# A change to a kernel

A Trainium2 kernel in Tile. Each change is traced through the code before it is run; then its result is given, and at the end why.

## The inputs

From the reference program:

~~~python
D_MODEL = 2048
BATCH = 1
SEQ = 256
DEPTH = 1
GRID_W = 64
WIN_H = 8
WIN_W = 16
Q_BLOCK = 128
HEAD_DIM = 128
NA_WIDTH = D_MODEL // 2
NA_HEADS = NA_WIDTH // HEAD_DIM
SSM_WIDTH = D_MODEL // 4
SSM_CH = 16
SSM_GROUPS = SSM_WIDTH // SSM_CH
SSM_STATE = 64
MEM_WIDTH = D_MODEL // 4
MEM_HEADS = 4
MEM_HEAD_DIM = MEM_WIDTH // MEM_HEADS
N_MEM = 256
MIX_WIDTH = NA_WIDTH + SSM_WIDTH + MEM_WIDTH
IN_WIDTH = 3 * NA_WIDTH + SSM_WIDTH + MEM_WIDTH
D_FF = 4 * D_MODEL
EPS = 1e-6
DT_MIN = 1e-3
DT_MAX = 1e-1
LAM_RE_MAX = -1e-4
kernel_name = "hybrid_natten_s5_memory_block"
_first_inputs = setup_inputs
_narrow_inputs = setup_inputs
~~~

The reference program's inputs, by name, type and shape:

~~~text
x: float32 [1, 256, 2048]
mem: float32 [1, 256, 2048]
norm_mix_pre: float32 [1, 2048]
w_in: float32 [1, 2048, 4096]
na_rpb: float32 [1, 8, 15, 31]
ssm_lam_re: float32 [1, 2, 32, 64]
ssm_lam_im: float32 [1, 2, 32, 64]
ssm_log_dt: float32 [1, 2, 32]
ssm_b_re: float32 [1, 2, 32, 64, 16]
ssm_b_im: float32 [1, 2, 32, 64, 16]
ssm_c_re: float32 [1, 2, 32, 16, 64]
ssm_c_im: float32 [1, 2, 32, 16, 64]
ssm_d: float32 [1, 32, 16]
w_glu: float32 [1, 512, 512]
b_glu: float32 [1, 512]
mem_norm: float32 [1, 2048]
w_mem_kv: float32 [1, 2048, 1024]
out_norm_na: float32 [1, 1024]
out_norm_ssm: float32 [1, 512]
out_norm_mem: float32 [1, 512]
w_out: float32 [1, 2048, 2048]
norm_mix_post: float32 [1, 2048]
norm_mlp_pre: float32 [1, 2048]
w_ff1: float32 [1, 2048, 8192]
w_ff2: float32 [1, 8192, 2048]
norm_mlp_post: float32 [1, 2048]
~~~

## The kernel

This version passes the check below. Parts that the changes do not touch are left out, as marked.

~~~python
import math
from contextlib import ExitStack
import numpy as np
import concourse.bass as bass
import concourse.tile as tile
from concourse import mybir
from concourse._compat import with_exitstack
from concourse.masks import make_identity
F32 = mybir.dt.float32
F32R = mybir.dt.float32r
I32 = mybir.dt.int32
AF = mybir.ActivationFunctionType
ALU = mybir.AluOpType
AX = mybir.AxisListType
PSUM = bass.MemoryType.PSUM
S = 256
D = 2048
KT = D // 128
DFF = 4 * D
GRID_W = 64
WIN_H = 8
WIN_W = 16
NAH = 8
MEMH = 4
EPS = 1e-6
LAM_RE_MAX = -1e-4
SCALE = 128 ** -0.5
MASKED = -3.0e38
CH = 8
G1 = 14
HALF = DFF // 2 // 128
GLU_AT = 4
V_PRE, V_MEM, V_NA, V_SSM, V_MO, V_POST, V_MLP, V_BGLU, V_D, NV = 0, 16, 32, 40, 44, 48, 64, 80, 84, 88
def plan():
    p = []
    def k_outer(m, cols, rows=KT):
        for k in range(rows):
            p.extend((m, k, c) for c in cols)
    def out_outer(m, cols, ks):
        for c in cols:
            p.extend((m, k, c) for k in ks)
# ... lines 42 to 68 left out
def stream(mats):
    p = plan()
    out = np.empty((len(p) // CH, 128, CH, 128), np.float32)
    flat = {n: w.reshape(w.shape[0] // 128, 128, w.shape[1] // 128, 128) for n, w in mats.items()}
    for i, (m, k, c) in enumerate(p):
        out[i // CH, :, i % CH, :] = flat[m][k, :, c, :]
    return out.reshape(len(p) // CH, 128, CH * 128)
@with_exitstack
def hybrid_kernel(ctx: ExitStack, tc: tile.TileContext, A: dict, out: bass.AP, dbg=None):
    nc = tc.nc
    ctx.enter_context(tc.manual_schedule())
    mult, add, sub = ALU.mult, ALU.add, ALU.subtract
    V, G, ACT, PE = nc.vector, nc.gpsimd, nc.scalar, nc.tensor
    const = ctx.enter_context(tc.tile_pool(name="const", bufs=1))
    wpool = ctx.enter_context(tc.tile_pool(name="wpool", bufs=3))
    small = ctx.enter_context(tc.tile_pool(name="small", bufs=4))
    ps = ctx.enter_context(tc.tile_pool(name="ps", bufs=1, space=PSUM))
    def acc():
        return ps.tile([128, 512], F32, name="acc", tag="acc", bufs=4)
    def att():
        return ps.tile([128, 512], F32, name="att", tag="att", bufs=2)
    def big():
        return ps.tile([128, 1024], F32, name="big", tag="big", bufs=1)
    def tt(eng, o, a, b, op):
        eng.tensor_tensor(o, a, b, op=op)
    def stt(o, a, s, b, op0, op1):
        V.scalar_tensor_tensor(o, a, s, b, op0=op0, op1=op1)
    def ts(o, a, s1, op0, s2=None, op1=None, eng=None):
        if op1 is None:
            (eng or V).tensor_scalar(o, a, s1, None, op0=op0)
        else:
            (eng or V).tensor_scalar(o, a, s1, s2, op0=op0, op1=op1)
    def act(o, i, f=AF.Copy, **kw):
        ACT.activation(o, i, f, **kw)
    def split(h, l, src, g):
        act(h, src, AF.Copy, scale=g)
        stt(l, src, g, h.bitcast(F32), mult, sub)
    vecs = const.tile([128, NV], F32, name="vecs")
    ACT.dma_start(vecs, A["vecs"])
    lam = const.tile([128, 3, 32], F32, name="lam")
    ACT.dma_start(lam, A["lam"])
    ident = const.tile([128, 128], F32, name="ident")
    make_identity(nc, ident)
    ones = const.tile([128, 2], F32, name="ones")
    G.memset(ones, 1.0)
    def col(base, i=0):
        return vecs[:, base + i:base + i + 1]
    tasks = []
    room = [0.0, 0.0]
    TICK, CAP = 2600.0, 5000.0
    def dv(n, k=1):
        return k * (100 + 1.04 * n)
    def pl(n, k=1):
        return k * (130 + 2.25 * n)
    def spawn(gen, pri=1):
        i = sum(1 for t in tasks if t[0] <= pri)
        tasks.insert(i, (pri, gen))
        return gen
    def live(gen):
        return any(t[1] is gen for t in tasks)
    def step(gen):
        try:
            c = next(gen) or ()
            d, p, e = (tuple(c) + (0, 0, 0))[:3]
            room[0] += e - d
            room[1] += e - p
        except StopIteration:
            tasks[:] = [t for t in tasks if t[1] is not gen]
    def tick(d, p):
        room[0] = min(room[0] + TICK - d, CAP)
        room[1] = min(room[1] + TICK - p, CAP)
        for _, g in list(tasks):
            if room[0] <= 0 or room[1] <= 0:
                break
            step(g)
    def drain(g):
        while live(g):
            for _, t in list(tasks):
                step(t)
    def wait_for(g):
        while live(g):
            yield ()
    wsrc = A["w"]
    NCHUNK = wsrc.shape[0]
    AHEAD, PREF = 2, 3
    before_dma, before_conv = {}, {}
    pool_share = [False]
    on_pool = {}
# ... lines 157 to 159 left out
        cur, pos = -1, CH
        nd = nv = 0
    def w_dma(upto):
        while W.nd <= min(upto, NCHUNK - 1):
            c = W.nd
            for f in before_dma.pop(c, ()):
                f()
            W.raw[c] = wpool.tile([128, CH * 128], F32, name="wraw", tag="wraw", bufs=3)
            nc.sync.dma_start(W.raw[c], wsrc[c])
            W.nd += 1
    def w_conv(upto):
        while W.nv <= min(upto, NCHUNK - 1):
            c = W.nv
            w_dma(c)
            for f in before_conv.pop(c, ()):
                f()
            h = wpool.tile([128, CH * 128], F32R, name="wh", tag="wh", bufs=3)
            l = wpool.tile([128, CH * 128], F32R, name="wl", tag="wl", bufs=3)
            r = W.raw.pop(c)
            n = CH * 128
            cuts = [0, 256, n] if c == 0 else [0, n]
            on_pool[c] = pool_share[0] and room[1] > 2300.0 and room[0] < 3000.0
            for a, b in zip(cuts, cuts[1:]):
                act(h[:, a:b], r[:, a:b])
                tt(G if on_pool[c] else V, l[:, a:b], r[:, a:b], h[:, a:b].bitcast(F32), sub)
            W.con[c] = (h, l)
            W.nv += 1
            w_dma(c + PREF)
    def take(n):
        if W.pos == CH:
            if W.cur >= 0:
                del W.con[W.cur]
            W.cur += 1
            W.pos = 0
            w_conv(W.cur + AHEAD)
            if W.cur > 0:
                tick(0.0 if on_pool.get(W.cur + AHEAD) else 1200.0, 2400.0 if on_pool.get(W.cur + AHEAD) else 0.0)
        h, l = W.con[W.cur]
        a, b = W.pos * 128, (W.pos + n) * 128
        W.pos += n
        return h[:, a:b], l[:, a:b]
    def mm3(o, wh, wl, xh, xl, start, stop):
        PE.matmul(o, wh, xh, start=start, stop=False, skip_group_check=True)
        PE.matmul(o, wh, xl, start=False, stop=False, skip_group_check=True)
        PE.matmul(o, wl, xh, start=False, stop=stop, skip_group_check=True)
    def mm_tok(o, fh, fl, wh, wl, start, stop):
        PE.matmul(o, fh, wh, start=start, stop=False, skip_group_check=True)
        PE.matmul(o, fh, wl, start=False, stop=False, skip_group_check=True)
        PE.matmul(o, fl, wh, start=False, stop=stop, skip_group_check=True)
    def rms(srcs, inv, name, bank=att, bcast=True):
        p = bank()
        for t in range(2):
            for i, s in enumerate(srcs):
                PE.matmul(p[:, t:t + 1], s[:, t * 128:(t + 1) * 128], ones[:, 0:1], start=(i == 0),
                          stop=(i == len(srcs) - 1), skip_group_check=True)
        v = small.tile([128, 2], F32, name="rv", tag="rv")
        ts(v, p[:, 0:2], inv, mult, EPS, add)
        r = const.tile([128, 2], F32, name="rs_" + name)
        rsqrt(r, v)
        yield 2200, 0, 400
        if not bcast:
            return r, None
        yield ()
        b = const.tile([128, 256], F32, name="rb_" + name, tag="rb", bufs=3)
        for t in range(2):
            PE.matmul(p[:, 256 + t * 128:256 + (t + 1) * 128], r[:, t:t + 1].to_broadcast([128, 128]), ident,
                      start=True, stop=True, skip_group_check=True)
        act(b, p[:, 256:512])
        yield 0, 0, 400
        return r, b
    def run(g):
        while True:
            try:
                next(g)
            except StopIteration as e:
                return e.value
    def rsqrt(r, v):
        h = small.tile([128, 2], I32, name="rh", tag="rh")
        y = small.tile([128, 2], F32, name="ry", tag="ry")
        t = small.tile([128, 2], F32, name="rt", tag="rt")
        ts(h, v.bitcast(I32), 1, ALU.logical_shift_right)
        ts(y.bitcast(I32), h, -1.0, mult, 1597463007.0, add)
        for i in range(4):
            tt(V, t, y, y, mult)
            tt(V, t, t, v, mult)
            ts(t, t, -0.5, mult, 1.5, add)
            tt(V, r if i == 3 else y, y, t, mult)
    A1 = ExitStack()
    A2 = ExitStack()
    a1 = A1.enter_context(tc.tile_pool(name="a1", bufs=1, side="left"))
    a2 = A2.enter_context(tc.tile_pool(name="a2", bufs=1, side="right"))
    xH = a1.tile([128, KT, 256], F32R, name="xH", tag="x16", bufs=2)
    xL = a1.tile([128, KT, 256], F32R, name="xL", tag="x16", bufs=2)
    xst, mst = {}, {}
    sums = {}
    def stage_in(store, src, k0, k1):
        q = k0 // 4
        if q not in store:
            store[q] = a1.tile([128, 4, 256], F32, name="xst", tag="xst", bufs=2)
        nc.sync.dma_start(store[q][:, k0 - 4 * q:k1 - 4 * q, :], src[:, k0:k1, :])
    def sumsq(name, src, eng=None, **kw):
        if name not in sums:
            sums[name] = a1.tile([128, 256], F32, name="sum_" + name, tag="sums", bufs=2)
            act(sums[name], src, AF.Square, **kw)
            return
        q = a1.tile([128, 256], F32, name="sq", tag="sq", bufs=2)
        act(q, src, AF.Square, **kw)
        tt(G, sums[name], sums[name], q, add)
    def x_prep(k):
        src = xst[k // 4][:, k % 4, :]
        split(xH[:, k, :], xL[:, k, :], src, col(V_PRE, k))
        sumsq("x", src)
    memS = {}
    def m_prep(k):
        src = mst[k // 4][:, k % 4, :]
        m = a1.tile([128, 2, 256], F32R, name="memS", tag="asb", bufs=4)
        memS[k] = m
        split(m[:, 0, :], m[:, 1, :], src, col(V_MEM, k))
        sumsq("m", src)
    for k0, k1 in ((0, 1), (1, 2), (2, 4), (4, 8), (8, 12), (12, 16)):
        before_dma.setdefault(k0, []).append(lambda k0=k0, k1=k1: stage_in(xst, A["xT"], k0, k1))
    for k0 in range(0, 16, 4):
# ... lines 282 to 286 left out
    def t32(name):
        return const.tile([128, 32], F32, name=name)
    lr, th, r2, lbr, lbi, cfr, cfi = (t32(n) for n in ("lr", "th", "r2", "lbr", "lbi", "cfr", "cfi"))
    pw = const.tile([128, 7, 2, 32], F32, name="pw")
    def s32(name):
        return small.tile([128, 32], F32, name=name, tag=name, bufs=1)
    def exp32(o, x):
        t, n, r, p = s32("et"), s32("en"), s32("er"), s32("ep")
        ni = small.tile([128, 32], I32, name="eni", tag="eni", bufs=1)
# ... lines 296 to 306 left out
    def lam_task():
        LR, LI, LD = lam[:, 0, :], lam[:, 1, :], lam[:, 2, :]
# ... lines 309 to 388 left out
    def idx(ut, d):
        return slice(ut * 8 + d * 4, ut * 8 + d * 4 + 4)
    bpad, cpad = {}, {}
    def load_b(ut):
        bpad[ut] = a2.tile([128, 2, 2, 4, 32], F32, name="bpad", tag="bpad", bufs=1)
        nc.sync.dma_start(bpad[ut], A["b"][:, ut])
    def load_c(ut):
        cpad[ut] = a2.tile([128, 2, 2, 4, 32], F32, name="cpad", tag="cpad", bufs=1)
        nc.sync.dma_start(cpad[ut], A["c"][:, ut])
    W1, W1T, CC, TAB, HH = {}, {}, {}, {}, {}
    TABOK, units = set(), []
    def bc4(x, d, ut):
        return x[:, idx(ut, d)][:, :, None].to_broadcast([128, 4, 32])
    def prep_b(ut):
        load_b(ut)
        w = W1[ut] = a2.tile([128, 2, 2, 4, 64], F32, name="W1", tag="W1", bufs=1)
        b = bpad[ut]
        for d in range(2):
            ob = w[:, d, :, :, 32:64] if d == 0 else w[:, d, :, :, 0:32]
            ol = w[:, d, :, :, 0:32] if d == 0 else w[:, d, :, :, 32:64]
            t = a2.tile([128, 2, 4, 32], F32, name="pt", tag="pt", bufs=1)
            for (o, s, r_, i_) in ((ob, b[:, d], cfr, cfi), (ol, ob, lbr, lbi)):
                tt(V, t, s, bc4(i_, d, ut)[:, None].to_broadcast([128, 2, 4, 32]), mult)
                tt(V, o, s, bc4(r_, d, ut)[:, None].to_broadcast([128, 2, 4, 32]), mult)
                tt(V, o[:, 0], o[:, 0], t[:, 1], sub)
                tt(V, o[:, 1], o[:, 1], t[:, 0], add)
                yield 2 * dv(256) + 2 * dv(128),
        yield ()
        wt = W1T[ut] = a2.tile([128, 2, 2, 2, 128], F32, name="W1T", tag="W1T", bufs=2)
        for d in range(2):
            p = att()
            for c in range(2):
                for h in range(2):
                    PE.transpose(p[:, (2 * c + h) * 128:(2 * c + h + 1) * 128],
                                 w[:, d, c, 2 * h:2 * h + 2, :].rearrange("p a b -> p (a b)"), ident)
            act(wt[:, d].rearrange("p a b c -> p (a b c)"), p)
            yield 0, 0, 440
    def prep_c(ut):
        load_c(ut)
        c = cpad[ut]
        cc = CC[ut] = a2.tile([128, 2, 2, 2, 4, 32], F32, name="CC", tag="CC", bufs=1)
        for d in range(2):
            C, L = cc[:, d, 0], cc[:, d, 1]
            G.tensor_copy(C[:, 0], c[:, d, 0])
            ts(C[:, 1], c[:, d, 1], -1.0, mult, 0.0, add, eng=G)
            t = a2.tile([128, 2, 4, 32], F32, name="pt2", tag="pt2", bufs=1)
            tt(G, t, C, bc4(lbi, d, ut)[:, None].to_broadcast([128, 2, 4, 32]), mult)
            tt(G, L, C, bc4(lbr, d, ut)[:, None].to_broadcast([128, 2, 4, 32]), mult)
            tt(G, L[:, 0], L[:, 0], t[:, 1], add)
            tt(G, L[:, 1], L[:, 1], t[:, 0], sub)
            yield 0, 1000 + 2 * pl(256) + 2 * pl(128)
    BD = const.tile([128, 2, 128], F32, name="BD")
    G.memset(BD, 0.0)
    def k0(ut):
        p = att()
        w, cc = W1[ut], CC[ut]
        for d in range(2):
            for q in range(4):
                b = (32, 64) if d == 0 else (0, 32)
                for c in range(2):
                    PE.matmul(p[32 * q:32 * q + 32, d * 32:d * 32 + 32], w[:, d, c, q, b[0]:b[1]],
                              cc[:, d, 0, c, q, :], start=(c == 0), stop=(c == 1), skip_group_check=True,
                              tile_position=(0, 32 * q))
        for q in range(4):
            r = slice(32 * q, 32 * q + 32)
            act(BD[r, :, r], p[r, 0:64].rearrange("p (a b) -> p a b", a=2))
        stt(BD, ident[:, None, :].to_broadcast([128, 2, 128]), col(V_D, ut), BD, mult, add)
    def table(ut, d):
        T = TAB[ut, d] = a2.tile([128, 2, 4, 128], F32, name="tab", tag="tab", bufs=2)
        t = a2.tile([128, 2, 4, 64], F32, name="tabt", tag="tabt", bufs=1)
        G.memset(T[:, 0, :, 0:1], 1.0)
        G.memset(T[:, 1, :, 0:1], 0.0)
        for l in range(7):
            k = 1 << l
            def p(c):
                return pw[:, l, c, idx(ut, d)][:, None, :, None].to_broadcast([128, 2, 4, k])
            E, O = T[:, :, :, 0:k], T[:, :, :, k:2 * k]
            tt(G, t[:, :, :, 0:k], E, p(1), mult)
            tt(G, O, E, p(0), mult)
            tt(G, O[:, 0], O[:, 0], t[:, 1, :, 0:k], sub)
            tt(G, O[:, 1], O[:, 1], t[:, 0, :, 0:k], add)
            if l in (3, 4, 5):
                yield 0, {3: 2800, 4: 1200, 5: 2200}[l]
        yield 0, 4100
        TABOK.add((ut, d))
    uT = a2.tile([128, 4, 256], F32, name="uT")
    U2 = a2.tile([128, 8, 128], F32, name="U2")
    def unit(ut, d):
        X = big()
        X5 = X.rearrange("p (h c s m) -> p h c s m", h=2, c=2, s=2)
        for c in range(2):
            for q in range(4):
                h = 64 * (q % 2)
                PE.matmul(X5[:, q % 2, c, q // 2, :], W1T[ut][h:h + 64, d, c, q // 2, :], U2[h:h + 64, 2 * ut + q // 2, :],
                          start=True, stop=True, skip_group_check=True)
        T = TAB[ut, d]
        AB = a2.tile([128, 2, 2, 512], F32, name="AB", tag="AB", bufs=2)
        a, b = AB[:, 0], AB[:, 1]
        a4 = a.rearrange("p c (q m) -> p c q m", q=4)
        b4 = b.rearrange("p c (q m) -> p c q m", q=4)
        for c in range(2):
            Xc = X5[:, :, c].rearrange("p h s m -> p s h m")
            tt(V, a4[:, c].rearrange("p (s h) m -> p s h m", s=2), Xc,
               T[:, 0].rearrange("p (s h) m -> p s h m", s=2), mult)
            tt(V, b4[:, c].rearrange("p (s h) m -> p s h m", s=2), Xc,
               T[:, 1].rearrange("p (s h) m -> p s h m", s=2), mult)
        yield dv(512, 4), 0, 1750
        tt(V, a[:, 0], a[:, 0], b[:, 1], add if d == 0 else sub)
        tt(V, a[:, 1], a[:, 1], b[:, 0], sub if d == 0 else add)
        yield dv(512, 2),
        for q in range(4):
            i = ut * 8 + d * 4 + q
            for c in range(2):
                z = a[:, c, q * 128:(q + 1) * 128]
                if d:
                    z = z[:, ::-1]
                V.tensor_tensor_scan(z, r2[:, i:i + 1].to_broadcast([128, 128]), z, 0.0, op0=mult, op1=add)
            if q == 1:
                yield dv(130, 4),
        yield dv(130, 4),
        Hd = HH[ut, d] = a2.tile([128, 2, 4, 128], F32, name="H", tag="H", bufs=2)
        tt(V, Hd, a4, T[:, 0][:, None].to_broadcast([128, 2, 4, 128]), mult)
        tt(G, b4, a4, T[:, 1][:, None].to_broadcast([128, 2, 4, 128]), mult)
        units.append(1)
        yield dv(1024), pl(1024)
        tt(G, Hd[:, 0], Hd[:, 0], b4[:, 1], sub if d == 0 else add)
        tt(G, Hd[:, 1], Hd[:, 1], b4[:, 0], add if d == 0 else sub)
        yield 0, pl(512, 2)
    yg = a2.tile([128, 4, 256], F32, name="yg")
    yHL = {}
    def ssm_out(ut):
        p = att()
        for i in range(2):
            PE.matmul(p[:, i * 128:(i + 1) * 128], BD[:, i, :], uT[:, ut, i * 128:(i + 1) * 128], start=(i == 0),
                      stop=False, skip_group_check=True)
        for i in range(2):
            for d in range(2):
                lam_c = (d == 0) == (i == 0)
                for c in range(2):
                    for q in range(4):
                        o0, h0, n = (0, 0, 128) if not lam_c else (1, 0, 127) if d == 0 else (0, 1, 127)
                        PE.matmul(p[32 * q:32 * q + 32, i * 128 + o0:i * 128 + o0 + n],
                                  CC[ut][:, d, 1 if lam_c else 0, c, q, :], HH[ut, d][:, c, q, h0:h0 + n],
                                  start=False, stop=(d == 1 and c == 1), skip_group_check=True,
                                  tile_position=(0, 32 * q))
        y = a2.tile([128, 256], F32, name="gy", tag="gy", bufs=1)
        t = a2.tile([128, 256], F32, name="gt", tag="gt", bufs=1)
        act(y, p[:, 0:256])
        act(t, p[:, 0:256], AF.Square)
        yield 0, 0, 2500
        ts(t, t, 0.044715, mult, 1.0, add, eng=G)
        tt(G, t, t, y, mult)
        act(t, t, AF.Tanh, scale=math.sqrt(2.0 / math.pi))
        yield 0, pl(256, 2)
        stt(yg[:, ut, :], t, 1.0, y, add, mult)
        if dbg:
            dbg(f"y{ut}", y)
        yield dv(256),
    ssm_done = []
    def tab_task():
        for n in range(8):
            while n - len(units) >= 2:
                yield ()
            yield from table(n // 2, n % 2)
    def ssm_task():
        yield from prep_b(0)
        while not ssm_done:
            yield ()
        for ut in range(4):
            yield from prep_c(ut)
            for d in range(2):
                while (ut, d) not in TABOK:
                    yield ()
                yield from unit(ut, d)
                if d == 0:
                    k0(ut)
                    yield 500, 0, 600
            nx = prep_b(ut + 1) if ut < 3 else iter(((), ()))
            for c in (next(nx), next(nx)):
                yield c
            yield from ssm_out(ut)
            yield from nx
        yield from ssm_fin()
    def ssm_fin():
        yHL["H"] = a2.tile([128, 4, 256], F32R, name="yH", tag="AB", bufs=2)
        yHL["L"] = a2.tile([128, 4, 256], F32R, name="yL", tag="AB", bufs=2)
        half = const.tile([128, 1], F32, name="half")
        V.memset(half, 0.5)
        for ut in range(4):
            split(yHL["H"][:, ut, :], yHL["L"][:, ut, :], yg[:, ut, :], half)
            yield dv(256),
    def att_task(qk, vt, bias, hl, name, gcol):
        q, k = qk[:, 0, :], qk[:, 1, :]
        yield ()
        p = att()
        for t in range(2):
            PE.matmul(p[:, t * 256:(t + 1) * 256], q[:, t * 128:(t + 1) * 128], k, start=True, stop=True,
                      skip_group_check=True)
        P = a1.tile([128, 2, 256], F32, name="P", tag="asb", bufs=4)
        Pf = P.rearrange("p a b -> p (a b)")
        if bias is None:
            ts(Pf, p, -SCALE, mult)
        else:
            stt(Pf, p, -SCALE, bias.rearrange("p a b -> p (a b)"), mult, sub)
        mn = small.tile([128, 2], F32, name="mn", tag="mn")
        sm = small.tile([128, 2], F32, name="sm", tag="sm")
        V.tensor_reduce(mn, P, axis=AX.X, op=ALU.min)
        for t in range(2):
            act(P[:, t, :], P[:, t, :], AF.Exp, bias=mn[:, t:t + 1], scale=-1.0, accum_out=sm[:, t:t + 1])
        V.reciprocal(sm, sm)
        for t in range(2):
            ts(P[:, t, :], P[:, t, :], sm[:, t:t + 1], mult)
        yield 2 * dv(512) + 700, 0, 860
        yield ()
        p = att()
        for kt in range(2):
            for t in range(2):
                PE.transpose(p[:, kt * 256 + t * 128:kt * 256 + (t + 1) * 128], P[:, t, kt * 128:(kt + 1) * 128],
                             ident)
        PT = a1.tile([128, 2, 256], F32, name="PT", tag="asb", bufs=4)
        act(PT.rearrange("p a b -> p (a b)"), p)
        yield 0, 0, 440
        p = att()
        for kt in range(2):
            PE.matmul(p[:, 0:256], vt[:, kt, :], PT[:, kt, :], start=(kt == 0), stop=(kt == 1),
                      skip_group_check=True)
        if gcol is None:
            act(hl, p[:, 0:256])
        else:
            split(hl[0], hl[1], p[:, 0:256], gcol)
        sumsq(name, p[:, 0:256])
        yield dv(256) if gcol is not None else 0, pl(256), 860
    def first():
        yield from lam_task()
        spawn(tab_task(), 8)
        yield from ssm_task()
    st = spawn(first(), 9)
    st_rx = {}
    def rx_task():
        yield ()
        st_rx["t"], st_rx["b"] = yield from rms([sums["x"]], 1.0 / D, "x", acc)
    pu = big()
    pq = [att(), att()]
    def g0out(o):
        return pu[:, o * 256:(o + 1) * 256] if o < 4 else pq[(o - 4) // 2][:, (o % 2) * 256:(o % 2) * 256 + 256]
    for k in range(KT):
        if k == 14:
            rx = spawn(rx_task(), pri=1)
        for o in range(8):
            wh, wl = take(1)
            mm3(g0out(o), wh, wl, xH[:, k, :], xL[:, k, :], start=(k == 0 and o % 2 == 0), stop=(k == KT - 1))
    qkm = a1.tile([128, MEMH, 2, 256], F32, name="qkm")
    drain(rx)
    def g0_evac():
        b = st_rx["b"]
        tt(V, uT, pu.rearrange("p (a b) -> p a b", a=4), b[:, None, :].to_broadcast([128, 4, 256]), mult)
        for j in range(2):
            tt(V, qkm[:, 2 * j:2 * j + 2, 0, :], pq[j].rearrange("p (a b) -> p a b", a=2),
               b[:, None, :].to_broadcast([128, 2, 256]), mult)
        yield dv(1024) + dv(512, 2),
        for q in range(4):
            for i in range(2):
# ... lines 651 to 663 left out
    def rm_task():
        yield ()
        st_rx["mt"], st_rx["mb"] = yield from rms([sums["m"]], 1.0 / D, "m")
    pk = [acc(), acc()]
    pv = [acc(), acc()]
    def mem_k(k):
        for o in range(4):
            wh, wl = take(1)
            m = memS[k]
            mm3(pk[o // 2][:, (o % 2) * 256:(o % 2) * 256 + 256], wh, wl, m[:, 0, :], m[:, 1, :],
                start=(k == 0 and o % 2 == 0), stop=(k == KT - 1))
    def mem_v(k):
        wh, wl = take(4)
        m = memS[k]
        for t in range(2):
            s = slice(t * 128, (t + 1) * 128)
            mm_tok(pv[t], m[:, 0, s], m[:, 1, s], wh, wl, start=(k == 0), stop=(k == KT - 1))
# ... lines 681 to 692 left out
    mixm = a1.tile([128, 2, MEMH, 256], F32R, name="mixm")
    yna = a1.tile([128, NAH, 256], F32, name="yna")
    rsX, rbX = st_rx["t"], st_rx["b"]
    memt = []
    vm = a1.tile([128, 2, 512], F32, name="v", tag="v", bufs=2)
# ... lines 698 to 702 left out
    def mem_task():
        for h in range(MEMH):
            yield from att_task(qkm[:, h], vm[:, :, h * 128:(h + 1) * 128], None, (mixm[:, 0, h, :], mixm[:, 1, h, :]),
                                "mo", col(V_MO, h))
        r, b = yield from rms([sums["mo"]], 1.0 / 512, "mo")
        st_rx["mo"] = b
# ... lines 709 to 711 left out
    def load_bias(h):
        biasT[h] = a1.tile([128, 2, 256], F32, name="bias", tag="xst", bufs=2)
        nc.sync.dma_start(biasT[h], A["bias"][h])
    for g in range(2):
# ... lines 716 to 721 left out
        vt = a1.tile([128, 2, 512], F32, name="v", tag="v", bufs=2)
        for t in range(2):
            act(vt[:, t, :], pv2[t], AF.Copy, scale=rsX[:, t:t + 1])
        for h in range(4 * g, 4 * g + 4):
# ... lines 726 to 732 left out
            qk = a1.tile([128, 2, 256], F32, name="qk", tag="qk", bufs=2)
# ... lines 734 to 738 left out
    acc1 = a1.tile([128, 16, 256], F32, name="acc1", tag="x16", bufs=2)
    mixn = a1.tile([128, 2, NAH, 256], F32R, name="mixn", tag="x16", bufs=2)
    def na_fin():
        for h in range(NAH):
            yield from wait_for(naT[h])
            split(mixn[:, 0, h, :], mixn[:, 1, h, :], yna[:, h, :], col(V_NA, h))
            yield dv(256),
        r, b = yield from rms([sums["na"]], 1.0 / 1024, "na")
        st_rx["na"] = b
    nf = spawn(na_fin(), pri=1)
    def pair2(ap, o):
        return ap[:, o:o + 2, :].rearrange("p a b -> p (a b)")
    for o in range(0, 16, 2):
        pp = acc()
# ... lines 753 to 761 left out
    def glu():
# ... lines 763 to 769 left out
        def fin():
            hb = const.tile([128, 4], F32, name="hb")
            ts(hb, vecs[:, V_BGLU:V_BGLU + 4], 0.5, mult)
            g4 = const.tile([128, 4], F32, name="g4")
            ts(g4, vecs[:, V_SSM:V_SSM + 4], 0.25, mult)
            for o in range(4):
                t = a2.tile([128, 256], F32, name="gt", tag="gt", bufs=1)
# ... lines 777 to 783 left out
            mixs["H"] = a2.tile([128, 4, 256], F32R, name="mixsH", tag="AB", bufs=2)
            mixs["L"] = a2.tile([128, 4, 256], F32R, name="mixsL", tag="AB", bufs=2)
            for o in range(4):
                tt(V, yg[:, o, :], yg[:, o, :], b, mult)
                split(mixs["H"][:, o, :], mixs["L"][:, o, :], yg[:, o, :], g4[:, o:o + 1])
                yield dv(256, 2),
            if dbg:
                dbg("ys", yg.rearrange("p a b -> p (a b)"))
        return spawn(fin(), pri=1)
    gl = None
    for o in range(0, 16, 2):
        if o == 2 * GLU_AT:
            drain(st)
            gl = glu()
        pp = acc()
        for j in range(2):
            for k in range(8):
                wh, wl = take(1)
                mm3(pp[:, j * 256:(j + 1) * 256], wh, wl, mixn[:, 0, k, :], mixn[:, 1, k, :], start=(k == 0),
                    stop=(k == 7))
        t = a1.tile([128, 2, 256], F32, name="wt", tag="asb", bufs=4)
        tt(V, t, pp.rearrange("p (a b) -> p a b", a=2), st_rx["na"][:, None, :].to_broadcast([128, 2, 256]), mult)
        tt(G, acc1[:, o:o + 2, :], acc1[:, o:o + 2, :], t, add)
    drain(gl)
    pool_share[0] = False
    last = []
    s2 = a1.tile([128, 2, 256], F32, name="s2")
    for o in range(0, 16, 2):
        pp = acc()
        for j in range(2):
            for k in range(4):
                wh, wl = take(1)
                mm3(pp[:, j * 256:(j + 1) * 256], wh, wl, mixs["H"][:, k, :], mixs["L"][:, k, :], start=(k == 0),
                    stop=(k == 3))
        a = acc1[:, o:o + 2, :]
        tt(V, a, pp.rearrange("p (a b) -> p a b", a=2), a, add)
        if o == 0:
            act(s2, a, AF.Square)
        else:
            q = a1.tile([128, 2, 256], F32, name="sq2", tag="asb", bufs=4)
            act(q, a, AF.Square)
            if o < 14:
                tt(G, s2, s2, q, add)
            else:
                last.append(q)
        for j in range(2):
            if o < 14:
                act(acc1[:, o + j, :], acc1[:, o + j, :], AF.Copy, scale=col(V_POST, o + j))
    A2.close()
    B = ExitStack()
    bp = B.enter_context(tc.tile_pool(name="bp", bufs=1, side="right"))
    x1 = bp.tile([128, KT, 256], F32, name="x1")
    for k in range(0, KT, 4):
        nc.sync.dma_start(x1[:, k:k + 4, :], A["xT"][:, k:k + 4, :])
    hH = bp.tile([128, KT, 256], F32R, name="hH")
    hL = bp.tile([128, KT, 256], F32R, name="hL")
    q = last[0]
    r1, b1 = run(rms([s2[:, 0, :], s2[:, 1, :], q[:, 0, :], q[:, 1, :]], 1.0 / D, "r1"))
    for j in (14, 15):
        act(acc1[:, j, :], acc1[:, j, :], AF.Copy, scale=col(V_POST, j))
    if dbg:
        dbg("m1", acc1.rearrange("p a b -> p (a b)"))
    def h_prep(k):
        t = acc1[:, k, :]
        tt(V, t, t, b1, mult)
        tt(V, x1[:, k, :], x1[:, k, :], t, add)
        split(hH[:, k, :], hL[:, k, :], x1[:, k, :], col(V_MLP, k))
    for k in range(3):
        h_prep(k)
    pg = [acc() for _ in range(4)] + [att(), att()] + [big()]
    def g1out(o):
        return (pg[o // 2] if o < 12 else pg[6])[:, (o % 2) * 256:(o % 2) * 256 + 256]
    for k in range(KT):
        if 0 < k < KT - 2:
            h_prep(k + 2)
        for o in range(G1):
            wh, wl = take(1)
            mm3(g1out(o), wh, wl, hH[:, k, :], hL[:, k, :], start=(k == 0 and o % 2 == 0), stop=(k == KT - 1))
    A1.close()
    C = ExitStack()
    cp = C.enter_context(tc.tile_pool(name="cp", bufs=1, side="left"))
    fH = cp.tile([128, HALF, 256], F32R, name="fH", tag="fH")
    fL = cp.tile([128, HALF, 256], F32R, name="fL", tag="fL")
    x1t = cp.tile([128, 2, D], F32, name="x1t")
    facc = cp.tile([128, 2, D], F32, name="facc")
    g3t = {}
    def load_g3(o):
        g3t[o] = cp.tile([128, 512], F32, name="g3", tag="g3", bufs=2)
        nc.sync.dma_start(g3t[o], A["g3"][:, o * 512:(o + 1) * 512].to_broadcast([128, 512]))
    fs = small.tile([128, 2, 4], F32, name="fs", bufs=1)
    def f_evac(src, o):
        r = cp.tile([128, 512], F32, name="fr", tag="fr", bufs=2)
        f = cp.tile([128, 512], F32, name="ff", tag="ff", bufs=2)
        act(r, src, AF.Relu)
        tt(V, f, r, r, mult)
        act(pair2(fH, o), r, AF.Square)
        tt(V, pair2(fL, o), f, pair2(fH, o).bitcast(F32), sub)
    def g1_evac():
        for o in range(0, G1, 2):
            src = pg[o // 2][:, 0:512]
            f_evac(src, o)
            yield dv(512, 2),
    s3 = cp.tile([128, 256], F32, name="s3")
    def x1_task():
        for k in range(KT):
            if k == 0:
                act(s3, x1[:, 0, :], AF.Square)
            else:
                q = cp.tile([128, 256], F32, name="sq3", tag="sq3", bufs=1)
# ... lines 893 to 902 left out
        rt, _ = yield from rms([s3], 1.0 / D, "r2", bcast=False)
        st_rx["r2"] = rt
    ge = spawn(g1_evac(), 2)
    for half in range(2):
# ... lines 907 to 920 left out
        for o in range(4):
            po = [acc(), acc()]
            for k in range(HALF):
                wh, wl = take(4)
                for t in range(2):
                    s = slice(t * 128, (t + 1) * 128)
                    mm_tok(po[t], fH[:, k, s], fL[:, k, s], wh, wl, start=(k == 0), stop=(k == HALF - 1))
            c = slice(o * 512, (o + 1) * 512)
            if half == 1:
                load_g3(o)
            for t in range(2):
                if half == 0:
                    act(facc[:, t, c], po[t])
                else:
                    tt(V, facc[:, t, c], po[t], facc[:, t, c], add)
                    q = cp.tile([128, 512], F32, name="ff", tag="ff", bufs=2)
                    act(q, facc[:, t, c], AF.Square, accum_out=fs[:, t, o:o + 1])
                    if o < 3:
                        tt(G, facc[:, t, c], facc[:, t, c], g3t[o][:, :], mult)
        if half == 0:
            fH = cp.tile([128, HALF, 256], F32R, name="fH", tag="fH")
            fL = cp.tile([128, HALF, 256], F32R, name="fL", tag="fL")
    rt = st_rx["r2"]
    r22, r24, v, r = (small.tile([128, 2], F32, name=n, bufs=1) for n in ("r22", "r24", "fv", "fr2"))
    tt(V, r22, rt, rt, mult)
    tt(V, r24, r22, r22, mult)
    V.tensor_reduce(v, fs, axis=AX.X, op=add)
    tt(V, v, v, r24, mult)
    ts(v, v, 1.0 / D, mult, EPS, add)
    rsqrt(r, v)
    tt(V, r, r, r22, mult)
    o, c = 3, slice(3 * 512, 4 * 512)
    for t in range(2):
        tt(V, facc[:, t, c], facc[:, t, c], g3t[o][:, :], mult)
    for t in range(2):
        for o in range(4):
            c = slice(o * 512, (o + 1) * 512)
            stt(facc[:, t, c], facc[:, t, c], r[:, t:t + 1], x1t[:, t, c], mult, add)
            if o % 2:
                c2 = slice((o - 1) * 512, (o + 1) * 512)
                nc.sync.dma_start(out[t, :, c2], facc[:, t, c2])
    C.close()
    B.close()
PERM = np.concatenate([np.arange(0, S, 2), np.arange(1, S, 2)])
def arrange(inputs):
    I = {k: np.asarray(v) for k, v in inputs.items()}
    f = lambda n: I[n][0]
    def fmajor(a):
        return np.ascontiguousarray(a.T.reshape(KT, 128, a.shape[0]).transpose(1, 0, 2))
    def cols(v):
        return v.reshape(-1, 128).T
    A = {}
    A["w"] = stream({n: f(n) for n in ("w_in", "w_mem_kv", "w_glu", "w_out", "w_ff1", "w_ff2")})
    A["xT"] = fmajor(I["x"][0][PERM])
    A["memT"] = fmajor(I["mem"][0])
    A["vecs"] = np.ascontiguousarray(np.concatenate(
        [cols(f(n)) for n in ("norm_mix_pre", "mem_norm", "out_norm_na", "out_norm_ssm", "out_norm_mem",
                              "norm_mix_post", "norm_mlp_pre", "b_glu")] + [cols(f("ssm_d").reshape(-1))], axis=1))
    A["g3"] = np.ascontiguousarray(f("norm_mlp_post").reshape(1, D))
    def per_state(v):
        return v.reshape(2, 4, 4, 2, 64).transpose(3, 4, 1, 0, 2).reshape(128, 32)
    ldt = np.broadcast_to(f("ssm_log_dt")[:, :, None], (2, 32, 64))
    A["lam"] = np.ascontiguousarray(np.stack([per_state(f("ssm_lam_re")), per_state(f("ssm_lam_im")), per_state(ldt)],
                                             axis=1))
    def blocks(re, im):
        z = np.zeros((2, 64, 4, 2, 2, 4, 2, 16), np.float32)
        for c, a in enumerate((re, im)):
            a = a.reshape(2, 4, 4, 2, 64, 16).transpose(3, 4, 1, 0, 2, 5)
            for j in range(2):
                z[j, :, :, :, c, :, j, :] = a[j]
        return z.reshape(128, 4, 2, 2, 4, 32)
# ... lines 992 to 1006 left out
def kernel(**inputs):
# ... lines 1008 to 1011 left out
    A = {k[3:-5]: nc.dram_tensor(k, v.shape, mybir.dt.from_np(v.dtype), kind="ExternalInput").ap()
         for k, v in arrays.items()}
    out = nc.dram_tensor("out_0_dram", (2, 128, D), F32, kind="ExternalOutput").ap()
# ... lines 1015 to 1020 left out
~~~

## The check

Each version is built for the chip and then run in the instruction-level simulator with its race detector on. The run must end, and the outputs must be finite and agree with the reference within bounds. A version can fail by a data race, a semaphore race, a deadlock, NaN or inf, wrong values, a read of memory that it has not written, or a refusal by the build. The simulator fills memory that was never written with NaN and refuses most reads of bytes that still belong to an earlier tile. Tile gives a tile its slot at its first write; tiles of one tag take their slots in the order in which the code first writes them, while other ready work may be reordered; a deadlock over slots is found when the kernel is built.

## Change 1, to the kernel above

~~~diff
--- before.py
+++ after.py
@@ -103,14 +103,24 @@
     def split(h, l, src, g):
         act(h, src, AF.Copy, scale=g)
         stt(l, src, g, h.bitcast(F32), mult, sub)
+    BD = const.tile([128, 2, 128], F32, name="BD")
+    V.memset(BD, 0.0)
+    dummy = small.tile([128, 2], F32, name="dummy", bufs=1)
+    act(dummy, BD[:, 0, 0:2], AF.Exp)
     vecs = const.tile([128, NV], F32, name="vecs")
-    ACT.dma_start(vecs, A["vecs"])
+    nc.sync.dma_start(vecs, A["vecs"])
     lam = const.tile([128, 3, 32], F32, name="lam")
     ACT.dma_start(lam, A["lam"])
+    def keep_warm(p, n):
+        for _ in range(n):
+            PE.matmul(p[:, 0:128], BD[:, 0, :], BD[:, 1, :], start=True, stop=True, skip_group_check=True)
+    keep_warm(acc(), 18)
     ident = const.tile([128, 128], F32, name="ident")
     make_identity(nc, ident)
     ones = const.tile([128, 2], F32, name="ones")
     G.memset(ones, 1.0)
+    mhalf = const.tile([128, 2], F32, name="mhalf")
+    G.memset(mhalf, -0.5)
     def col(base, i=0):
         return vecs[:, base + i:base + i + 1]
     tasks = []
@@ -193,7 +203,7 @@
             W.pos = 0
             w_conv(W.cur + AHEAD)
             if W.cur > 0:
-                tick(0.0 if on_pool.get(W.cur + AHEAD) else 1200.0, 2400.0 if on_pool.get(W.cur + AHEAD) else 0.0)
+                tick(0.0 if on_pool.get(W.cur + AHEAD) else 1800.0 if W.cur < 32 else 1200.0, 2400.0 if on_pool.get(W.cur + AHEAD) else 0.0)
         h, l = W.con[W.cur]
         a, b = W.pos * 128, (W.pos + n) * 128
         W.pos += n
@@ -206,7 +216,7 @@
         PE.matmul(o, fh, wh, start=start, stop=False, skip_group_check=True)
         PE.matmul(o, fh, wl, start=False, stop=False, skip_group_check=True)
         PE.matmul(o, fl, wh, start=False, stop=stop, skip_group_check=True)
-    def rms(srcs, inv, name, bank=att, bcast=True):
+    def rms(srcs, inv, name, bank=att, bcast=True, root=None, copy=True):
         p = bank()
         for t in range(2):
             for i, s in enumerate(srcs):
@@ -215,15 +225,20 @@
         v = small.tile([128, 2], F32, name="rv", tag="rv")
         ts(v, p[:, 0:2], inv, mult, EPS, add)
         r = const.tile([128, 2], F32, name="rs_" + name)
-        rsqrt(r, v)
-        yield 2200, 0, 400
+        (root or rsqrt)(r, v)
+        yield 2700, 0, 400
         if not bcast:
             return r, None
-        yield ()
-        b = const.tile([128, 256], F32, name="rb_" + name, tag="rb", bufs=3)
+        if copy:
+            yield ()
+            yield ()
+        p = bank()
         for t in range(2):
             PE.matmul(p[:, 256 + t * 128:256 + (t + 1) * 128], r[:, t:t + 1].to_broadcast([128, 128]), ident,
                       start=True, stop=True, skip_group_check=True)
+        if not copy:
+            return r, p[:, 256:512]
+        b = const.tile([128, 256], F32, name="rb_" + name, tag="rb", bufs=3)
         act(b, p[:, 256:512])
         yield 0, 0, 400
         return r, b
@@ -239,11 +254,18 @@
         t = small.tile([128, 2], F32, name="rt", tag="rt")
         ts(h, v.bitcast(I32), 1, ALU.logical_shift_right)
         ts(y.bitcast(I32), h, -1.0, mult, 1597463007.0, add)
-        for i in range(4):
+        ts(v, v, 0.5, mult)
+        for i in range(3):
             tt(V, t, y, y, mult)
-            tt(V, t, t, v, mult)
-            ts(t, t, -0.5, mult, 1.5, add)
-            tt(V, r if i == 3 else y, y, t, mult)
+            stt(t, t, 1.0 if i < 2 else -1.0, v, mult, mult)
+            stt(r if i == 2 else y, t, -1.5 if i < 2 else 1.5, y, add, mult)
+    def rsqrt_pool(r, v):
+        y = small.tile([128, 2], F32, name="ry", tag="ry")
+        t = small.tile([128, 2], F32, name="rt", tag="rt")
+        tt(G, y, v, mhalf, ALU.pow)
+        tt(V, t, y, y, mult)
+        stt(t, t, -0.5, v, mult, mult)
+        stt(r, t, 1.5, y, add, mult)
     A1 = ExitStack()
     A2 = ExitStack()
     a1 = A1.enter_context(tc.tile_pool(name="a1", bufs=1, side="left"))
@@ -437,8 +459,6 @@
             tt(G, L[:, 0], L[:, 0], t[:, 1], add)
             tt(G, L[:, 1], L[:, 1], t[:, 0], sub)
             yield 0, 1000 + 2 * pl(256) + 2 * pl(128)
-    BD = const.tile([128, 2, 128], F32, name="BD")
-    G.memset(BD, 0.0)
     def k0(ut):
         p = att()
         w, cc = W1[ut], CC[ut]
@@ -492,10 +512,10 @@
                T[:, 0].rearrange("p (s h) m -> p s h m", s=2), mult)
             tt(V, b4[:, c].rearrange("p (s h) m -> p s h m", s=2), Xc,
                T[:, 1].rearrange("p (s h) m -> p s h m", s=2), mult)
+        big_free.append(1)
         yield dv(512, 4), 0, 1750
         tt(V, a[:, 0], a[:, 0], b[:, 1], add if d == 0 else sub)
         tt(V, a[:, 1], a[:, 1], b[:, 0], sub if d == 0 else add)
-        yield dv(512, 2),
         for q in range(4):
             i = ut * 8 + d * 4 + q
             for c in range(2):
@@ -503,17 +523,16 @@
                 if d:
                     z = z[:, ::-1]
                 V.tensor_tensor_scan(z, r2[:, i:i + 1].to_broadcast([128, 128]), z, 0.0, op0=mult, op1=add)
-            if q == 1:
-                yield dv(130, 4),
-        yield dv(130, 4),
+            if q == 0:
+                yield dv(512, 2) + dv(130, 2),
+        yield dv(130, 6),
         Hd = HH[ut, d] = a2.tile([128, 2, 4, 128], F32, name="H", tag="H", bufs=2)
         tt(V, Hd, a4, T[:, 0][:, None].to_broadcast([128, 2, 4, 128]), mult)
         tt(G, b4, a4, T[:, 1][:, None].to_broadcast([128, 2, 4, 128]), mult)
         units.append(1)
-        yield dv(1024), pl(1024)
         tt(G, Hd[:, 0], Hd[:, 0], b4[:, 1], sub if d == 0 else add)
         tt(G, Hd[:, 1], Hd[:, 1], b4[:, 0], add if d == 0 else sub)
-        yield 0, pl(512, 2)
+        yield dv(1024), pl(1024) + pl(512, 2)
     yg = a2.tile([128, 4, 256], F32, name="yg")
     yHL = {}
     def ssm_out(ut):
@@ -535,6 +554,7 @@
         t = a2.tile([128, 256], F32, name="gt", tag="gt", bufs=1)
         act(y, p[:, 0:256])
         act(t, p[:, 0:256], AF.Square)
+        h_free.update((2 * ut, 2 * ut + 1))
         yield 0, 0, 2500
         ts(t, t, 0.044715, mult, 1.0, add, eng=G)
         tt(G, t, t, y, mult)
@@ -550,24 +570,34 @@
             while n - len(units) >= 2:
                 yield ()
             yield from table(n // 2, n % 2)
+    prepb, prepc, k0s, unit_end, big_free = set(), set(), set(), set(), []
+    def until(f):
+        while not f():
+            yield ()
+    def prep_task():
+        for ut in range(4):
+            yield from until(lambda: ut == 0 or ut - 1 in k0s)
+            yield from prep_b(ut)
+            prepb.add(ut)
+    def unit_task(par):
+        for n in range(par, 8, 2):
+            ut, d = n // 2, n % 2
+            yield from until(lambda: ssm_done and ut in prepb and (ut, d) in TABOK and len(big_free) == n
+                             and n - len(units) < 2 and (n < 2 or n - 2 in h_free))
+            yield from unit(ut, d)
+            unit_end.add(n)
+    h_free = set()
     def ssm_task():
-        yield from prep_b(0)
-        while not ssm_done:
-            yield ()
         for ut in range(4):
             yield from prep_c(ut)
-            for d in range(2):
-                while (ut, d) not in TABOK:
-                    yield ()
-                yield from unit(ut, d)
-                if d == 0:
-                    k0(ut)
-                    yield 500, 0, 600
-            nx = prep_b(ut + 1) if ut < 3 else iter(((), ()))
-            for c in (next(nx), next(nx)):
-                yield c
+            yield from until(lambda: ut in prepb)
+            k0(ut)
+            k0s.add(ut)
+            yield 500, 0, 600
+            yield from until(lambda: 2 * ut + 1 in unit_end)
+            yield ()
+            yield ()
             yield from ssm_out(ut)
-            yield from nx
         yield from ssm_fin()
     def ssm_fin():
         yHL["H"] = a2.tile([128, 4, 256], F32R, name="yH", tag="AB", bufs=2)
@@ -608,6 +638,7 @@
         PT = a1.tile([128, 2, 256], F32, name="PT", tag="asb", bufs=4)
         act(PT.rearrange("p a b -> p (a b)"), p)
         yield 0, 0, 440
+        yield ()
         p = att()
         for kt in range(2):
             PE.matmul(p[:, 0:256], vt[:, kt, :], PT[:, kt, :], start=(kt == 0), stop=(kt == 1),
@@ -620,9 +651,12 @@
         yield dv(256) if gcol is not None else 0, pl(256), 860
     def first():
         yield from lam_task()
-        spawn(tab_task(), 8)
-        yield from ssm_task()
-    st = spawn(first(), 9)
+        spawn(tab_task(), 7)
+        spawn(prep_task(), 6)
+        spawn(unit_task(0), 4)
+        spawn(unit_task(1), 4)
+    spawn(first(), 2)
+    st = spawn(ssm_task(), 5)
     st_rx = {}
     def rx_task():
         yield ()
@@ -806,8 +840,23 @@
         tt(G, acc1[:, o:o + 2, :], acc1[:, o:o + 2, :], t, add)
     drain(gl)
     pool_share[0] = False
-    last = []
+    last = {}
     s2 = a1.tile([128, 2, 256], F32, name="s2")
+    def post2(o):
+        yield ()
+        a = acc1[:, o:o + 2, :]
+        if o == 0:
+            act(s2, a, AF.Square)
+        else:
+            q = a1.tile([128, 2, 256], F32, name="sq2", tag="asb", bufs=4)
+            act(q, a, AF.Square)
+            if o < 12:
+                tt(G, s2, s2, q, add)
+            else:
+                last[o] = q
+        for j in range(2):
+            ts(acc1[:, o + j, :], acc1[:, o + j, :], col(V_POST, o + j), mult, 0.0, add, eng=G)
+        yield 0, pl(512, 2)
     for o in range(0, 16, 2):
         pp = acc()
         for j in range(2):
@@ -815,20 +864,13 @@
                 wh, wl = take(1)
                 mm3(pp[:, j * 256:(j + 1) * 256], wh, wl, mixs["H"][:, k, :], mixs["L"][:, k, :], start=(k == 0),
                     stop=(k == 3))
-        a = acc1[:, o:o + 2, :]
-        tt(V, a, pp.rearrange("p (a b) -> p a b", a=2), a, add)
-        if o == 0:
-            act(s2, a, AF.Square)
-        else:
-            q = a1.tile([128, 2, 256], F32, name="sq2", tag="asb", bufs=4)
-            act(q, a, AF.Square)
-            if o < 14:
-                tt(G, s2, s2, q, add)
-            else:
-                last.append(q)
-        for j in range(2):
-            if o < 14:
-                act(acc1[:, o + j, :], acc1[:, o + j, :], AF.Copy, scale=col(V_POST, o + j))
+            if o == 14:
+                tt(V, acc1[:, o + j, :], pp[:, j * 256:(j + 1) * 256], acc1[:, o + j, :], add)
+        if o < 14:
+            a = acc1[:, o:o + 2, :]
+            tt(V, a, pp.rearrange("p (a b) -> p a b", a=2), a, add)
+            pt = spawn(post2(o), 1)
+    drain(pt)
     A2.close()
     B = ExitStack()
     bp = B.enter_context(tc.tile_pool(name="bp", bufs=1, side="right"))
@@ -837,8 +879,12 @@
         nc.sync.dma_start(x1[:, k:k + 4, :], A["xT"][:, k:k + 4, :])
     hH = bp.tile([128, KT, 256], F32R, name="hH")
     hL = bp.tile([128, KT, 256], F32R, name="hL")
-    q = last[0]
-    r1, b1 = run(rms([s2[:, 0, :], s2[:, 1, :], q[:, 0, :], q[:, 1, :]], 1.0 / D, "r1"))
+    q = a1.tile([128, 2, 256], F32, name="sq2", tag="asb", bufs=4)
+    for j in range(2):
+        act(q[:, j, :], acc1[:, 14 + j, :], AF.Square)
+    q12 = last[12]
+    r1, b1 = run(rms([s2[:, 0, :], s2[:, 1, :], q12[:, 0, :], q12[:, 1, :], q[:, 0, :], q[:, 1, :]], 1.0 / D, "r1",
+                     root=rsqrt_pool, copy=False))
     for j in (14, 15):
         act(acc1[:, j, :], acc1[:, j, :], AF.Copy, scale=col(V_POST, j))
     if dbg:
@@ -944,21 +990,27 @@
     r22, r24, v, r = (small.tile([128, 2], F32, name=n, bufs=1) for n in ("r22", "r24", "fv", "fr2"))
     tt(V, r22, rt, rt, mult)
     tt(V, r24, r22, r22, mult)
+    lastf = [cp.tile([128, 512], F32, name="fr", tag="fr", bufs=2) for _ in range(2)]
     V.tensor_reduce(v, fs, axis=AX.X, op=add)
     tt(V, v, v, r24, mult)
     ts(v, v, 1.0 / D, mult, EPS, add)
-    rsqrt(r, v)
+    rsqrt_pool(r, v)
     tt(V, r, r, r22, mult)
     o, c = 3, slice(3 * 512, 4 * 512)
     for t in range(2):
-        tt(V, facc[:, t, c], facc[:, t, c], g3t[o][:, :], mult)
-    for t in range(2):
-        for o in range(4):
+        tt(G, lastf[t], facc[:, t, c], g3t[3][:, :], mult)
+    for o in range(4):
+        for t in range(2):
             c = slice(o * 512, (o + 1) * 512)
-            stt(facc[:, t, c], facc[:, t, c], r[:, t:t + 1], x1t[:, t, c], mult, add)
-            if o % 2:
-                c2 = slice((o - 1) * 512, (o + 1) * 512)
-                nc.sync.dma_start(out[t, :, c2], facc[:, t, c2])
+            if o == 1:
+                act(facc[:, t, c], facc[:, t, c], AF.Copy, scale=r[:, t:t + 1])
+                tt(G, facc[:, t, c], facc[:, t, c], x1t[:, t, c], add)
+            else:
+                stt(facc[:, t, c], facc[:, t, c] if o < 3 else lastf[t], r[:, t:t + 1], x1t[:, t, c], mult, add)
+    for o in (0, 2, 1, 3):
+        for t in range(2):
+            c = slice(o * 512, (o + 1) * 512)
+            nc.sync.dma_start(out[t, :, c], facc[:, t, c])
     C.close()
     B.close()
 PERM = np.concatenate([np.arange(0, S, 2), np.arange(1, S, 2)])
~~~

### Trace

1. Hunks in order.
   - Top: BD moves up (V memset), `dummy` Exp, vecs DMA to sync, 18 `keep_warm` matmuls into an `acc` tile, new `mhalf`.
   - `take`: tick cost 1800 for W.cur < 32.
   - `rms`: gains `root` and `copy`, calls `bank()` a second time, and with `copy=False` returns `p[:, 256:512]` in PSUM.
   - `rsqrt`: three folded steps; new `rsqrt_pool`.
   - Old BD removed.
   - `unit`: appends to `big_free`, some yields dropped. `ssm_out` fills `h_free`.
   - SSM work is split into `prep_task`, two `unit_task`s and `ssm_task`.
   - `att_task`: one more yield. Spawns and priorities change.
   - Out-projection tail: `post2`, `last` becomes a dict.
   - `r1` call: six sources, `root=rsqrt_pool, copy=False`.
   - Final: `lastf` under tag fr, Pool multiplies, four-column-block output order.

2. Top block. BD is written whole by `V.memset` before `act(dummy, ...)` and before the warm matmuls read it. The `acc` tile for those matmuls has no reader, so it holds one of four slots only until PE is past it. Off-diagonal BD stays zero, since `k0` writes only `BD[r, :, r]` and then adds `ident*D`. This closes.

3. `rsqrt` arithmetic: v becomes v/2. Trip 0: t = y²·v/2, y' = (t−1.5)·y, which is minus the Newton value. Trip 1 squares it, and (t−1.5)·y' turns positive again. Trip 2: t = −y²·v/2, r = (t+1.5)·y. The signs end positive. `rsqrt_pool` takes v^−0.5 through `mhalf`, memset to −0.5, followed by one Newton step. Values hold; whether Pool accepts `pow` is something the Trainium skill does not say.

4. Unit bookkeeping. Unit 0 needs `len(big_free) == 0`; unit 1 needs 1, appended after unit 0's last read of X, so the single `big` slot is never claimed before its reads are issued. Unit 2 needs `0 in h_free`, set in `ssm_out(0)` after its HH matmuls; `ssm_out(0)` waits for unit 1 to end. Hence at most two units are open, matching AB bufs=2 and H bufs=2. Unit 7 needs 5 in `h_free`, from `ssm_out(2)`. `prep_b(ut)` waits for `k0(ut-1)`, the last W1 reader. W1T slot ut−2 is free because `k0(ut-1)` follows `ssm_out(ut-2)`. The slots close.

5. Is `lbi` written before `prep_c(0)` reads it? Formerly `ssm_task` followed `lam_task`; now `st = spawn(ssm_task(), 5)` starts at once beside `first()` at priority 2. The first tick gives room[0] = 2600−1800 = 800. `ssm_task` is stepped in the same tick only if the first `lam_task` step leaves room positive. The yields of `lam_task` are left out, so this is a possible read before write, not a certain one.

6. `rms` with `copy=True`: the first p is read by `ts` before the yield, and the second is written and read by `act` with no yield between, so no `att` slot is held across a yield. For `rx_task` the bank is `acc`, with four slots. This closes.

7. The tail. `post2(o)` for o = 0..12 squares before scaling. s2 holds o = 0..10, `last[12]` the sixth pair's successor, and the new q covers columns 14 and 15; all 16 columns are summed. `drain(pt)` runs before A2 closes, and the earlier post2 tasks are ahead at equal priority. Columns 14 and 15 are scaled by the ACT loop afterwards. This closes.

8. The `r1` call with `copy=False`. The default is `bank=att`, tag att, `bufs=2`. First `p = bank()` is tile A, second is tile B. `return r, p[:, 256:512]` makes `b1` a view of B. V may read one PSUM tensor input, and `tt(V, t, t, b1, mult)` has just one, so the operand is legal. How long is B held? `h_prep(k)` reads `b1` for k = 0..2 before the loop, then `if 0 < k < KT - 2: h_prep(k + 2)` reads it at k = 1 (h_prep 3) up to k = 13 (h_prep 15).

9. Which tiles follow with tag att? `pg = [acc() for _ in range(4)] + [att(), att()] + [big()]`. pg[4] = C, pg[5] = D. `g1out(o)` uses pg[4] at o = 8, 9 and pg[5] at o = 10, 11, first written at k = 0. First-write order is A, B, C, D over two slots. C gets A's slot after `ts(v, p[:, 0:2], ...)`. D needs B's slot, which is free only after h_prep(15).

10. Could h_prep(15) run while PE waits at k = 0, o = 10? It needs acc1, x1, b1 and hH, none of them from PE. But in written order it stands behind the weight conversions on ACT and V. With 14 blocks per k and 8 per chunk, o = 10 at k = 0 is block 10 of this phase, its second chunk. The k = 13 trip begins at block 182, in the 23rd chunk. By then `w_conv(W.cur + AHEAD)` has issued conversions more than 20 chunks past the stall. Tags wh and wl have three slots each, and a slot frees only when PE has consumed its chunk. PE is stopped in the second chunk, so within about three conversions ACT and V wait for PE, with h_prep(15) queued behind them.

11. The cycle is: PE waits for B's slot, B waits for V's h_prep(15), V and ACT wait for wh/wl slots, those wait for PE. Before the change `b1` was an SBUF copy, so B's predecessor was released by the `act`. Only hoisting the h_preps past blocked conversions would avoid it; `tc.manual_schedule()` together with the hand-placed ticks indicates that the written order is kept.

12. Final stage. `lastf` takes both fr slots, whose earlier tiles were read in `f_evac`. g3 for o = 3 is still live. Columns 0..2 were multiplied by g3 in the loop, and column 3 by Pool into `lastf`. Each output block is stored after its `stt` or its Pool add. This closes.

13. Ranking. The att slot cycle of steps 8 to 11 follows from printed lines and is found at build. The possible early read of `lbi` in step 5 depends on omitted yields and ranks second. The forecast is a deadlock, with the remaining doubt on whether the scheduler may hoist the h_prep work.

Verdict before the run: it deadlocks (chance of passing: 6 in 100).

### Result

The version deadlocked.

~~~text
DeadlockException: Deadlock detected!
Tile att_5322 (needed by I-5366, InstMatmult from kernel.py::212) is waiting for a slot of tag 'att' (without tag= or offset=, a tile's tag is its name) of pool 'ps' (bufs=2); all of that tag's slots are held by att_5300, att_5321.
Tile wh_5388 (needed by I-5390, InstActivation from kernel.py::102) is waiting for a slot of tag 'wh' (without tag= or offset=, a tile's tag is its name) of pool 'wpool' (bufs=3); all of that tag's slots are held by wh_5223, wh_5324, wh_5354.
Tile wraw_5392 (needed by I-5393, InstDMACopy from kernel.py::178) is waiting for a slot of tag 'wraw' (without tag= or offset=, a tile's tag is its name) of pool 'wpool' (bufs=3); all of that tag's slots are held by wraw_5227, wraw_5328, wraw_5358.
If the tiles on a line above must be live at the same time, raise bufs= for their tag or give some of them another tag.
  line 1067, in kernel: with tile.TileContext(nc) as tc:
~~~

## Trying a fix

Steps 8 to 11 found it. att_5300 is the tile behind `b1`, att_5321 is pg[4], and att_5322 is pg[5]; wh_5388 and wraw_5392 are the stalled weight side. `b1` needs PSUM outside tag att: pg[6] leaves columns 512 to 1023 of `big` unused.

~~~diff
--- before.py
+++ after.py
@@ -884,6 +884,7 @@
         act(q[:, j, :], acc1[:, 14 + j, :], AF.Square)
     q12 = last[12]
+    pbig = big()
     r1, b1 = run(rms([s2[:, 0, :], s2[:, 1, :], q12[:, 0, :], q12[:, 1, :], q[:, 0, :], q[:, 1, :]], 1.0 / D, "r1",
-                     root=rsqrt_pool, copy=False))
+                     bank=lambda: pbig[:, 512:1024], root=rsqrt_pool, copy=False))
     for j in (14, 15):
         act(acc1[:, j, :], acc1[:, j, :], AF.Copy, scale=col(V_POST, j))
@@ -897,5 +898,5 @@
     for k in range(3):
         h_prep(k)
-    pg = [acc() for _ in range(4)] + [att(), att()] + [big()]
+    pg = [acc() for _ in range(4)] + [att(), att()] + [pbig]
     def g1out(o):
         return (pg[o // 2] if o < 12 else pg[6])[:, (o % 2) * 256:(o % 2) * 256 + 256]
~~~

Both att slots now serve only pg[4] and pg[5], so PE need not wait for `h_prep(15)`. `b1` stays in PSUM, in the second bank of `pbig`, while blocks 12 and 13 accumulate in its first; the `start=True` clears stay in separate banks. No PSUM is added. The remaining risks are a dependency drawn across the two banks of one tile, Pool's `pow`, and the early read of `lbi` from step 5, which the deadlock could have hidden. Chance of passing: 80 in 100.

The patched version passed the check.

The pass confirms that moving `b1` out of tag `att` ends the slot cycle, and that neither Pool's `pow` nor the order around `lbi` fails the check; the patched version was not run on a chip. The patch cures the fault for the check and keeps `copy=False`. It gives up the separate tiles for the root sums and the broadcast, whose order `r` already fixes. No other printed `rms` call passes `copy=False`.

## Why change 1 failed

The rule is that a slot is freed only after its tile's last use, and a read through a view that is handed on counts as a use of the tile behind it. It comes from Tile's handling of tags, where every tile after the first `bufs` waits for an earlier one to be released.

The `pg` line asked for two `att` tiles before the change too. There `act(b, p[:, 256:512])` copied the broadcast to SBUF, so the PSUM tile was done with before `pg` needed its slot.

On a chip. The build stops while the instructions are being ordered, so no program exists and nothing reaches a chip.

The trace in hindsight. Steps 8 to 11 decided it. The counts hold on recount, given that the phase starts on a chunk boundary: block 10 lies in the second chunk, block 182 in the 23rd.

One phrase in step 10 is wrong: "none of them from PE". `b1` is written by `PE.matmul` in `rms`, though before the stall, so the conclusion stands.

Step 5 rested on left-out `lam_task` lines; the patched version keeps that spawn order and passed, which settles the `lbi` doubt for the simulator. It likewise settles the Pool `pow` of step 3 for the check. Step 11's expectation that the scheduler would not hoist h_prep is borne out by the deadlock.

To carry over. When a change returns a PSUM view in place of an SBUF copy, find the view's last reader and the later tile of that tag that needs its slot. The build deadlocks if that reader cannot run until the later tile has been written. Queue order and the slots of other tags count among what the reader waits for.
